# A change to a kernel

A Trainium2 kernel in raw Bass. Each change is traced through the code before it is run; then its result is given, and at the end why.

## The inputs

From the reference program:

~~~python
D_MODEL = 2048
BATCH = 1
SEQ = 256
DEPTH = 1
DEC_BATCH = 8
DEC_SEQ = 4
PAST_LEN = 2048
PAGE_SIZE = 128
N_HEADS = 16
HEAD_DIM = 64
ATTN_WIDTH = N_HEADS * HEAD_DIM
POOL_WIDTH = D_MODEL - ATTN_WIDTH
IN_WIDTH = 3 * ATTN_WIDTH + POOL_WIDTH
POOL_WINDOWS = (2, 4, 8, 16)
N_POOL_GROUPS = len(POOL_WINDOWS)
POOL_GROUP_WIDTH = POOL_WIDTH // N_POOL_GROUPS
POOL_BUF = max(POOL_WINDOWS) - 1
DILATED = ((128, 1), (512, 4), (2048, 16))
MAX_WINDOW = max(w for w, _ in DILATED)
QBLOCK = 128
NUM_BUCKETS = 32
MAX_DISTANCE = MAX_WINDOW
N_GROUPS = 4
EXPERTS_PER_GROUP = 4
N_EXPERTS = N_GROUPS * EXPERTS_PER_GROUP
TOP_K_INNER = 2
D_EXPERT = 512
EPS = 1e-6
SCALE = HEAD_DIM ** -0.5
NEG_INF = -1e30
kernel_name = 'hymba_pool_dilated_hmoe_step'
_drawn_inputs = setup_inputs
def setup_inputs(seed: int = 0) -> dict:
    key = jax.random.key(seed)
    ks = jax.random.split(key, 24)
    win_buf = min(MAX_WINDOW, PAST_LEN)
    nrm = jax.random.normal
    def w(k, shape, fan_in):
        return nrm(k, shape, jnp.float32) * fan_in ** -0.5
    return {
        'x_prompt': nrm(ks[0], (BATCH, SEQ, D_MODEL), jnp.float32),
        'x_sample': nrm(ks[1], (DEC_BATCH, DEC_SEQ, D_MODEL), jnp.float32),
        'cache_k': nrm(ks[2], (DEPTH, DEC_BATCH, win_buf, N_HEADS, HEAD_DIM), jnp.float32),
        'cache_v': nrm(ks[3], (DEPTH, DEC_BATCH, win_buf, N_HEADS, HEAD_DIM), jnp.float32),
        'state_pool': nrm(ks[4], (DEPTH, DEC_BATCH, POOL_BUF, POOL_WIDTH), jnp.float32),
        'rel_bias': 0.5 * nrm(ks[5], (NUM_BUCKETS, N_HEADS), jnp.float32),
        'ln1_w': 1.0 + 0.1 * nrm(ks[6], (DEPTH, D_MODEL), jnp.float32),
        'w_in': w(ks[7], (DEPTH, D_MODEL, IN_WIDTH), D_MODEL),
        'q_norm_w': 1.0 + 0.1 * nrm(ks[8], (DEPTH, HEAD_DIM), jnp.float32),
        'k_norm_w': 1.0 + 0.1 * nrm(ks[9], (DEPTH, HEAD_DIM), jnp.float32),
        'w_pool': w(ks[10], (DEPTH, N_POOL_GROUPS, POOL_GROUP_WIDTH, POOL_GROUP_WIDTH), POOL_GROUP_WIDTH),
        'pool_scale': 1.0 + 0.1 * nrm(ks[11], (DEPTH, POOL_WIDTH), jnp.float32),
        'w_o': w(ks[12], (DEPTH, D_MODEL, D_MODEL), D_MODEL),
        'ln2_w': 1.0 + 0.1 * nrm(ks[13], (DEPTH, D_MODEL), jnp.float32),
        'w_router_group': w(ks[14], (DEPTH, D_MODEL, N_GROUPS), D_MODEL),
        'b_router_group': 0.01 * nrm(ks[15], (DEPTH, N_GROUPS), jnp.float32),
        'w_router_expert': w(ks[16], (DEPTH, D_MODEL, N_EXPERTS), D_MODEL),
        'b_router_expert': 0.01 * nrm(ks[17], (DEPTH, N_EXPERTS), jnp.float32),
        'w_gate': w(ks[18], (DEPTH, N_EXPERTS, D_MODEL, D_EXPERT), D_MODEL),
        'w_up': w(ks[19], (DEPTH, N_EXPERTS, D_MODEL, D_EXPERT), D_MODEL),
        'w_down': w(ks[20], (DEPTH, N_EXPERTS, D_EXPERT, D_MODEL), D_EXPERT),
    }
def setup_inputs(seed=0):
    import zlib
    import numpy as np
    out = dict(_drawn_inputs(seed))
    spreads = {}
    factors = {'q_norm_w': 2.925, 'b_router_group': 64.0, 'b_router_expert': 9.675}
    for name, (base, spread) in spreads.items():
        noise = np.random.default_rng([zlib.crc32(name.encode()), seed]).standard_normal(out[name].shape)
        drawn = base * np.exp(spread * noise) if base else spread * noise
        out[name] = __import__('jax').numpy.asarray(drawn.astype(out[name].dtype))
    for name, factor in factors.items():
        out[name] = (out[name] * factor).astype(out[name].dtype)
    return out
~~~

## The kernel

This version passes the check below. Parts that the changes do not touch are left out, as marked.

~~~python
from contextlib import ExitStack
import math
import numpy as np
import concourse.bass as bass
from concourse import mybir
from concourse.alu_op_type import AluOpType as ALU
F32 = mybir.dt.float32
I32 = mybir.dt.int32
BF16 = mybir.dt.bfloat16
ACT = mybir.ActivationFunctionType
AX = mybir.AxisListType
P = 128
D = 2048
DC = D // P
# ... lines 15 to 17 left out
CHUNKS = [(0, 128), (128, 128), (256, 32)]
H, HD = 16, 64
PAIRS = H // 2
AW = H * HD
PW = D - AW
# ... lines 23 to 28 left out
EPS = 1e-6
# ... lines 30 to 56 left out
def shape_constants():
# ... lines 58 to 104 left out
    for k, (t0, n) in enumerate(CHUNKS):
# ... lines 106 to 112 left out
        self.eng, self.sem, self.n = eng, sem, 0
# ... lines 114 to 129 left out
def build(nc, a, o, ctx):
    def sb(name, shape, dt=F32):
        return ctx.enter_context(nc.sbuf_tensor(name, shape, dt))
    def sem(name):
        return ctx.enter_context(nc.semaphore(name))
    ring = sb("ring", [P, SLOTS, SLOT])
    HT = sb("HT", [P, DC * TOK])
    X = sb("X", [P, 3 * D])
# ... lines 138 to 145 left out
    stat = sb("stat", [P, 160])
    pidx = sb("pidx", [P, 64], I32)
    gates = sb("gates", [P, (NQ + 4) * GV])
    PS = ctx.enter_context(nc.psum_tensor("PS", [P, 8, TILE], F32))
    hT = HT[:, :].rearrange("p (c t) -> p c t", t=TOK)
    x_rows = X[:, :].rearrange("p (c d) -> p c d", d=D)
# ... lines 152 to 159 left out
    relP = small[0:33, 572:588]
    sq_tmp = X[:, 0:2048]
    near_k = X[:, 2048:3072]
    gS = SF[0:H, 0:3, :].rearrange("p a n -> p (a n)")
# ... lines 164 to 181 left out
    T = ring[:, 4, :].rearrange("p (h n) -> p h n", h=H)
    c_one = ring[0:33, 5, 0:384]
    c_pool = ring[:, 5, 0:1792]
    wpool = ring[:, 5, 1792:3840].rearrange("p (g c e) -> p g c e", g=4, c=2)
    x1T = X[:, 0:DC * TOK].rearrange("p (c t) -> p c t", t=TOK)
    route = X[:, 4608:4608 + 653]
    R = X[:, 5264:5264 + 460]
    LG = X[0:20, 5728:5728 + TOK]
    Pm = Z[:, 2048:3200].rearrange("p (c k n) -> p c k n", c=3, k=3)
    GT = gates[:, 0:(NQ + 2) * GV].rearrange("p (n v) -> p n v", v=GV)
    GS = [gates[:, (NQ + 2 + n) * GV:(NQ + 3 + n) * GV] for n in range(2)]
    XG = [X[:, n * D:(n + 1) * D] for n in range(2)]
    HTG = [v.rearrange("p (c t) -> p c t", t=4 * CAP) for v in (HT[:, 0:4096], Z[:, 4096:8192])]
    OUT = [Z[:, 8192 + 2048 * n:10240 + 2048 * n] for n in range(2)]
    SGT = [Z[:, 256 * n:256 * n + 256].rearrange("p (h t) -> p h t", t=P) for n in range(2)]
    SIL, HID = Z[:, 512:1024], Z[:, 1024:1536]
    HIDT = Z[:, 1536:2048].rearrange("p (f t) -> p f t", t=P)
    SR, SG = Z[:, 3200:3456], Z[:, 3456:3712]
    selb = [ranks[:, 2 * P + 12 + 16 * c:2 * P + 28 + 16 * c] for c in range(PASSES)]
    slot_no = route[:, 2 * P + 1:2 * P + 1 + CAP]
    g_scr = nc.dram_tensor("g_scr", (H, 384), F32).ap()
    q_scr = nc.dram_tensor("q_scr", (NS, AW), F32).ap()
    x1_scr = nc.dram_tensor("x1_scr", (TOK, D), F32).ap()
    landed = [sem(f"landed{s}") for s in range(SLOTS)]
    x_in = [sem(f"x_in{k}") for k in range(3)]
    const_in, state_in = sem("const_in"), sem("state_in")
    one_in, keys_in, T_in, pool_in = (sem(n) for n in ("one_in", "keys_in", "T_in", "pool_in"))
    g_stored, x_again, route_in, x1_stored = sem("g_stored"), sem("x_again"), sem("route_in"), sem("x1_stored")
    stored, pstored = sem("stored"), sem("pstored")
# ... lines 211 to 217 stand in the diff
    k_in, q_in = [sem(f"k_in{n}") for n in range(3)], [sem(f"q_in{n}") for n in range(2)]
    q_stored, near_in, k_used, q_zero = sem("q_stored"), sem("near_in"), sem("k_used"), sem("q_zero")
    sTq, sTk, sTq_moved, sTk_moved = (sem(n) for n in ("sTq", "sTk", "sTq_moved", "sTk_moved"))
    kt_turned, ktn, near_done, near_moved, new_done, new_moved = (
        sem(n) for n in ("kt_turned", "ktn", "near_done", "near_moved", "new_done", "new_moved"))
    scored, sm_in, sm_exp, sm_norm, sm_turned, ptn_moved, ptm_moved = (
        sem(n) for n in ("scored", "sm_in", "sm_exp", "sm_norm", "sm_turned", "ptn_moved", "ptm_moved"))
    v_in = [sem(f"v_in{n}") for n in range(2)]
    vn_in, o_zero, o_done, os_moved, sOT, ot_moved = (
        sem(n) for n in ("vn_in", "o_zero", "o_done", "os_moved", "sOT", "ot_moved"))
    d_done, d_moved, y_done, y_moved = (sem(n) for n in ("d_done", "d_moved", "y_done", "y_moved"))
    pT, qk_moved, pS, s_added, p_negmax, p_exp, p_inv, p_norm = (
        sem(n) for n in ("pT", "qk_moved", "pS", "s_added", "p_negmax", "p_exp", "p_inv", "p_norm"))
    pPT, ppt_moved, pO, po_moved = (sem(n) for n in ("pPT", "ppt_moved", "pO", "po_moved"))
    tables_in, down_part = sem("tables_in"), sem("down_part")
    wo_done, wo_moved = sem("wo_done"), sem("wo_moved")
    rl_done, rl_moved, lgT_done, expd = sem("rl_done"), sem("rl_moved"), sem("lgT_done"), sem("expd")
    exp_in, oh_ready, rank_done, pm_ready, idx_done, idx_ready, gates_ready = (
        sem(n) for n in ("exp_in", "oh_ready", "rank_done", "pm_ready", "idx_done", "idx_ready", "gates_ready"))
    idx_copied, pool_turn, rows_ready = sem("idx_copied"), sem("pool_turn"), sem("rows_ready")
    x1_turned, x1_moved = sem("x1_turned"), sem("x1_moved")
    gathered = [sem(f"gathered{n}") for n in range(2)]
    scattered = [sem(f"scattered{n}") for n in range(2)]
    htg_turned, htg_moved, gs_ready, y_init = (sem(n) for n in ("htg_turned", "htg_moved", "gs_ready", "y_init"))
    sr_ready, sgt_done, sgt_moved, sel_ready, erank_done, combined, out_moved = (
        sem(n) for n in ("sr_ready", "sgt_done", "sgt_moved", "sel_ready", "erank_done", "combined", "out_moved"))
    g0_used, u0_used, d0_used = sem("g0_used"), sem("u0_used"), sem("d0_used")
    gate_done, up_done, sil_ready, hid_ready = sem("gate_done"), sem("up_done"), sem("sil_ready"), sem("hid_ready")
    hidT_done, hidT_moved, down_done, out_rows = sem("hidT_done"), sem("hidT_moved"), sem("down_done"), sem("out_rows")
    w_in_t = a["w_in"][0].rearrange("(c p) n -> p c n", p=P)
    w_o_t = a["w_o"][0].rearrange("(c p) n -> p c n", p=P)
    xp_t = a["x_prompt"][0].rearrange("(c p) d -> p c d", p=P)
    xs_t = a["x_sample"].rearrange("b t d -> (b t) d")
    def load_columns(q, w_t, col, par):
        for half in range(2):
            s = 2 * par + half
            q.dma_start(ring[:, s, :].rearrange("p (c n) -> p c n", n=TILE),
                        w_t[:, half * 8:half * 8 + 8, col:col + TILE]).then_inc(landed[s], 16)
    def mid_rows(q, name, b, dst, done):
        q.dma_start(dst, a[name][0, b, PAST - 512:PAST - NEAR].rearrange("(s p) h d -> p s (h d)", p=P)).then_inc(done, 16)
    def far_rows(q, name, b, dst, done):
        src = a[name][0, b, 0:PAST - 512].rearrange("(s x j) h d -> x s j (h d)", j=16, x=32)
        for t in range(DEC_T):
            q.dma_start(dst[t:P:4, :, :], src[:, :, t, :]).then_inc(done, 16)
    def near_rows(q, name, b, dst, done):
# ... lines 263 to 268 stand in the diff
    BASE_WO = [4] * 4
    BASE_MOE = [n + 2 for n in BASE_WO] + [0, 0]
    @block.sync
    def _(sp):
        sp.dma_start(x_rows[:, 0, :], xp_t[:, 0, :]).then_inc(x_in[0], 16)
        sp.dma_start(x_rows[0:NS, 2, :], xs_t).then_inc(x_in[2], 16)
        sp.dma_start(x_rows[:, 1, :], xp_t[:, 1, :]).then_inc(x_in[1], 16)
        sp.dma_start(c_one, a["c_bias"]).then_inc(one_in, 16)
        for par in range(2):
            load_columns(sp, w_in_t, par * TILE, par)
        sp.dma_start(c_keys, a["c_keys"][:, 0:KCOLS]).then_inc(keys_in, 16)
        sp.dma_start(relB[32:41], a["c_keys"][32:41, KCOLS:KCOLS + P]).then_inc(keys_in, 16)
        sp.dma_start(relB[0:32].rearrange("p (b h) -> p b h", h=H),
                     a["small"][0:32, 572:588].unsqueeze(1).to_broadcast([32, DEC_B, H])).then_inc(keys_in, 16)
        def keys(n):
            (far_rows if n % 2 else mid_rows)(sp, "cache_k", n // 2, k_tile[n % 3], k_in[n % 3])
        def queries(b):
            for t in range(DEC_T):
                sp.dma_start(q_tile[b % 2][t:P:4, :],
                             q_scr[b * DEC_T + t:b * DEC_T + t + 1, :].to_broadcast([32, AW])).then_inc(q_in[b % 2], 16)
        keys(0)
        sp.wait_ge(bias_mm, 1)
        keys(1)
        sp.wait_ge(h_turned, 12)
        near_rows(sp, "cache_k", 0, near_k, near_in)
        keys(2)
        sp.wait_ge(q_stored, 16)
        queries(0)
        queries(1)
        for n in range(3, 2 * DEC_B):
            sp.wait_ge(k_used, n - 2)
            if n % 2 == 0 and n > 2:
                queries(n // 2)
            keys(n)
        sp.wait_ge(near_moved, DEC_B)
        sp.wait_ge(z_moved, 3 + 18)
        for t in range(DEC_T):
            sp.dma_start(v_new[32 * t:32 * t + 32, :], z[0:NS, 2, 2 * AW:3 * AW]).then_inc(vn_in, 16)
        def values(b):
            n = b % 2
            near_rows(sp, "cache_v", b, v_tile[n][:, 6, :], v_in[n])
            mid_rows(sp, "cache_v", b, v_tile[n][:, 0:3, :], v_in[n])
            far_rows(sp, "cache_v", b, v_tile[n][:, 3:6, :], v_in[n])
        sp.wait_ge(k_used, 2 * DEC_B - 1)
        sp.dma_start(state, a["state_pool"][0].rearrange("b r n -> (b r) n")).then_inc(state_in, 16)
        sp.wait_ge(k_used, 2 * DEC_B)
        sp.dma_start(c_pool, a["c_pool"]).then_inc(pool_in, 16)
        sp.dma_start(wpool, a["w_pool"][0].rearrange("g (c p) e -> p g c e", p=P)).then_inc(pool_in, 16)
        sp.wait_ge(g_stored, 16)
        sp.dma_start(T, bass.AP(g_scr.tensor, 0, [[1, P], [384, H], [1, 256]])).then_inc(T_in, 16)
        sp.wait_ge(proj_done, 28)
        values(0)
        sp.wait_ge(proj_done, 32)
        values(1)
        for b in range(2, DEC_B):
            sp.wait_ge(o_done, b - 1)
# ... lines 325 to 333 left out
        sp.dma_start(z[:, 0:2, 0:D], xp_t).then_inc(x_again, 16)
        sp.dma_start(z[0:NS, 2, 0:D], xs_t).then_inc(x_again, 16)
# ... lines 336 to 343 left out
        def experts(it, par8):
# ... lines 345 to 351 left out
            def rows(s, w, half):
                for e in range(2):
                    sp.dma_start(ring[:, s + e, :].rearrange("p (f n) -> p f n", n=D),
# ... lines 355 to 381 left out
    def _(pool):
# ... lines 383 to 386 left out
        for n, name in ((1, "k"), (2, "v")):
            if n == 2:
                pool.wait_ge(z_moved, 3 + 18)
# ... lines 390 to 393 left out
        pool.wait_ge(z_moved, 3 + 24)
# ... lines 395 to 408 left out
        def scatter(n, added):
            to = bass.IndirectOffsetOnAxis(ap=pidx[:, 54 + 2 * n:55 + 2 * n], axis=0)
            if added:
                return pool.indirect_dma_start(out=o["y"], out_offset=to, in_=XG[n], in_offset=None,
                                               compute_op=ALU.add)
# ... lines 414 to 432 left out
            stage_rows(n, 0, n, n + 1)
            gather(n)
        pool.wait_ge(y_init, 32)
        pool.wait_ge(idx_ready, 1)
        experts(0)
        experts(1, last=True)
        pool.wait_ge(gathered[0], 16 * 3)
        most = pool.value_load(pidx[0:1, 52:53], min_val=0, max_val=2 * TOK)
        with pool.If(most > P):
            gather(1)
            pool.wait_ge(rows_ready, PASSES)
            with pool.Fori(1, 2 * PASSES) as c:
                with pool.Fori(0, 2) as j:
                    experts(c * 2 + j, added=True)
            for n in range(2):
                pool.wait_ge(gathered[n], 16 * (4 * PASSES + 1))
    @block.scalar
    def _(act):
        act.dma_start(eye2[:, :], a["c_eye"]).then_inc(const_in, 16)
        act.dma_start(small[:, 0:588], a["small"]).then_inc(const_in, 16)
        act.sem_inc(zT_moved, 2)
        act.sem_inc(zT_turned, 2)
        act.wait_ge(root_in, 1)
        act.activation(stat[:, 114:115], stat[:, 3:4], ACT.Square).then_inc(tables_in, 1)
        for k in (0, 2, 1):
            m = CHUNKS[k][1]
            act.wait_ge(x_in[k], 16)
            act.activation(Z[0:m, k * D:(k + 1) * D], x_rows[0:m, k, 0:D], ACT.Square,
# ... lines 461 to 468 stand in the diff
        act.dma_start(g_scr, gS).then_inc(g_stored, 16)
        def block_out(i, q, done, turn0):
            act.wait_ge(done, 8 * i + (q + 1))
            act.wait_ge(zT_turned, 8 * i + (8 * turn0 + q + 1))
            act.activation(zTs[:, q % 2, :], PS[:, q % 2, 0:TOK], ACT.Copy).then_inc(zT_moved, 1)
        def head_roots(w):
            for part in range(2):
                act.wait_ge(root_in, 3 + 2 * w + part)
                v = stat[:, 16:48] if part else stat[0:NS, 48:64]
                act.activation(v, v, ACT.Sqrt).then_inc(roots, 1)
        def near_turned(b):
            for g in range(2):
                act.wait_ge(kt_turned, 2 * b + g + 1)
                act.activation(KT[:, g * TILE:(g + 1) * TILE], PS[:, 6 + g, :], ACT.Copy).then_inc(ktn, 1)
            if b + 1 < DEC_B:
                near_rows(act, "cache_k", b + 1, near_k, near_in)
        def near_scores(b):
            if b == 0:
                act.wait_ge(g_stored, 16)
            act.wait_ge(near_done, b + 1)
# ... lines 489 to 494 stand in the diff
            if q in (3, 7) and i < 3:
                load_columns(act, w_in_t, (2 * i + 2 + q // 7) * TILE, q // 7)
            if q in (4, 7):
                par = q // 7
# ... lines 499 to 505 stand in the diff
                act.wait_ge(sTq, 1)
                act.wait_ge(q_zero, 1)
                for e in range(2):
                    r = slice(64 * e, 64 * e + 64)
                    act.activation(Qall[r].rearrange("p a (b e t) -> p (a b) e t", e=2, t=4)[:, :, e, :],
                                   PS[r, 6, 0:256].rearrange("p (x t) -> p x t", t=4), ACT.Copy).then_inc(sTq_moved, 1)
            if g >= 11 and g % 2 and g < 27:
                near_turned((g - 11) // 2)
            if g >= 12 and g % 2 == 0 and g < 28:
                near_scores((g - 12) // 2)
            if g == 21:
                head_roots(1)
                act.wait_ge(const_in, 32)
                act.activation(stat[:, 112:113], eye[:, 0:1], ACT.Exp).then_inc(tables_in, 1)
            if g == 25:
                act.wait_ge(sTk, 1)
                act.activation(kTn, PS[:, 5, 256:512].rearrange("p (a t) -> p a t", t=NS), ACT.Copy).then_inc(sTk_moved, 1)
            if g == 27:
                act.wait_ge(new_done, 1)
                act.activation(SF[:, 7, :].rearrange("p (b a e) -> p b a e", a=PAIRS, e=2),
                               PS[:, 5, 128:256].rearrange("p (a b e) -> p b a e", b=DEC_B, e=2),
                               ACT.Copy).then_inc(new_moved, 1)
            if g == 29:
                act.wait_ge(tables_in, 2)
                act.wait_ge(sm_in, 4)
                act.activation(Pf, Pf, ACT.Exp).then_inc(sm_exp, 1)
        act.wait_ge(sm_turned, 1)
        act.activation(PTn.rearrange("p b (h t) -> p t b h", t=4),
                       PS[:, 5, :].rearrange("p (t b h) -> p t b h", t=4, h=H), ACT.Copy).then_inc(ptn_moved, 1)
        def heads_turned(i):
            act.wait_ge(pT, i + 1)
            act.activation(qT, PS[:, 6, 0:256], ACT.Copy, scale=SCALE).then_inc(qk_moved, 1)
            act.activation(kT, PS[:, 6, 256:512], ACT.Copy).then_inc(qk_moved, 1)
        def pool_out(k):
            act.wait_ge(y_done, k + 1)
            act.activation(hT[:, 8 + k, :], PS[:, 7, 0:TOK], ACT.Identity, scale=pscale[:, k:k + 1]).then_inc(y_moved, 1)
        heads_turned(0)
        for i in range(PAIRS):
# ... lines 544 to 546 left out
            act.activation(dT[i // 2 % 2][:, i % 2, :], PS[:, 7, 0:TOK], ACT.Copy).then_inc(d_moved, 1)
            act.wait_ge(p_negmax, i + 1)
            for par in range(2):
                for q, (c0, c1) in enumerate(((0, 128), (128, 384))):
                    n = 2 * par + q
                    act.activation(PP[:, par, c0:c1], PP[:, par, c0:c1], ACT.Exp, bias=stat[:, 68 + n:69 + n],
                                   accum_out=stat[:, 76 + n:77 + n]).then_inc(p_exp, 1)
# ... lines 554 to 557 left out
            act.activation(OS, PS[:, 4, 0:256], ACT.Copy).then_inc(os_moved, 1)
            act.wait_ge(pPT, i + 1)
            act.activation(PPT, PS[:, 0:2, 0:384], ACT.Copy).then_inc(ppt_moved, 1)
# ... lines 561 to 563 left out
            act.activation(hT[:, i, 0:SEQ], PS[:, 4, 256:512], ACT.Copy).then_inc(po_moved, 1)
        for k in range(6, 8):
            pool_out(k)
        act.wait_ge(root_in, 7)
        for n in range(4 * 4 + 3):
            if n < 16:
                block_out(n // 8, n % 8, wo_done, 4)
            if n % 4 == 2 and n > 4:
                t = n // 4 - 1
                act.wait_ge(wo_moved, 3 * t + 6)
                for k, (t0, m) in enumerate(CHUNKS):
                    act.activation(z[0:m, k, D + t * TILE:D + (t + 1) * TILE], z[0:m, k, t * TILE:(t + 1) * TILE],
                                   ACT.Square, accum_out=stat[0:m, 96 + 4 * k + t:97 + 4 * k + t]).then_inc(squares, 1)
# ... lines 577 to 580 left out
        act.dma_start(o["y"][0:SEQ, :].rearrange("(c p) d -> p c d", p=P), z[:, 0:2, 0:D]).then_inc(y_init, 16)
        act.dma_start(o["y"][SEQ:TOK, :], z[0:NS, 2, 0:D]).then_inc(y_init, 16)
        act.wait_ge(const_in, 32)
        act.activation(stat[:, 113:114], eye[:, 0:1], ACT.Sqrt).then_inc(tables_in, 1)
        act.wait_ge(root_in, 8)
        act.activation(stat[:, 4:7], stat[:, 4:7], ACT.Sqrt).then_inc(roots, 1)
        act.wait_ge(rl_done, 1)
        act.activation(LG, PS[0:20, 5, 0:TOK], ACT.Copy).then_inc(rl_moved, 1)
# ... lines 589 to 592 left out
        def prepared(n, nth):
            act.wait_ge(sgt_done, nth)
            act.activation(SGT[n], PS[:, 7, 0:256].rearrange("p (h t) -> p h t", t=P), ACT.Copy).then_inc(sgt_moved, 1)
        def experts(it):
            for k in range(4):
                if k % 2:
                    prepared(1 - k // 2, it * 2 + (k // 2 + 2))
                act.wait_ge(gate_done, it * 4 + (k + 1))
                act.activation(SIL, PS[:, 0, :], ACT.Silu).then_inc(sil_ready, 1)
                act.wait_ge(hidT_done, it * 4 + (k + 1))
                act.activation(HIDT, PS[:, 2, :].rearrange("p (f t) -> p f t", t=P), ACT.Copy).then_inc(hidT_moved, 1)
                for q in range(4):
                    if q < 3:
                        act.wait_ge(down_part, it * 12 + (3 * k + q + 1))
                    else:
                        act.wait_ge(down_done, it * 4 + (k + 2))
                    act.activation(OUT[k % 2][:, q * TILE:(q + 1) * TILE], PS[:, 3 + q, :], ACT.Copy).then_inc(out_moved, 1)
        act.wait_ge(x1_stored, 16 * 8)
        act.wait_ge(y_init, 32)
        prepared(0, 1)
        with act.Fori(0, 2) as it:
            experts(it)
        act.wait_ge(idx_ready, 1)
        most = act.value_load(pidx[0:1, 52:53], min_val=0, max_val=2 * TOK)
        with act.If(most > P):
            with act.Fori(1, 2 * PASSES) as c:
                with act.Fori(0, 2) as j:
                    experts(c * 2 + j)
    @block.tensor
    def _(pe):
        def mm(out, lhsT, rhs, start, stop):
            return pe.matmul(out, lhsT, rhs, start=start, stop=stop, skip_group_check=True)
# ... lines 625 to 637 stand in the diff
                c = 4 * g + q
# ... lines 639 to 644 stand in the diff
                pe.wait_ge(zT_moved, 8 * i + (8 * turn0 + q + 3))
                if q % 4 == 0:
                    pe.wait_ge(moved, 6 * i + (3 * (q // 4) + 3))
                for k, (t0, m) in enumerate(CHUNKS):
                    ins = pe.transpose(PS[0:m, 2 + k, (q % 4) * P:(q % 4 + 1) * P], zTs[:, q % 2, t0:t0 + m], eye)
                ins.then_inc(zT_turned, 1)
            pe.wait_ge(zT_moved, 8 * i + (8 * turn0 + q + 1))
            for half in range(2):
                s = 2 * (q // 4) + half
                if q % 4 == 0:
                    pe.wait_ge(landed[s], 16 * i + 16 * (base[s] + 1))
                w = ring[:, s, :].rearrange("p (c n) -> p c n", n=TILE)
                for c in range(8):
                    cc = half * 8 + c
                    ins = mm(PS[:, q % 2, 0:TOK], w[:, c, (q % 4) * P:(q % 4 + 1) * P], hT[:, cc, :],
                             cc == 0, cc == DC - 1)
            ins.then_inc(done, 1)
            if q:
                turn_block(q - 1)
            if q == 7:
                turn_block(7)
        def turn_queries():
            pe.wait_ge(normed, 1)
            for pair in range(PAIRS):
                ins = pe.transpose(PS[:, 6, pair * NS:(pair + 1) * NS], z[0:NS, 2, pair * P:(pair + 1) * P],
                                   eye[0:NS, 0:NS])
            ins.then_inc(sTq, 1)
        def turn_near(b):
            pe.wait_ge(near_in, 16 * (b + 1))
# ... lines 674 to 682 left out
        def near_products(b):
# ... lines 684 to 688 left out
            for pair in range(PAIRS):
                ins = mm(PS[:, 5, pair * 8:pair * 8 + 8], KT[:, pair * P:(pair + 1) * P],
# ... lines 691 to 699 left out
        def new_products():
            pe.wait_ge(near_moved, DEC_B)
            for pair in range(PAIRS):
                for t in range(4):
                    ins = mm(PS[32 * t:32 * t + 32, 5, 128 + pair * H:128 + (pair + 1) * H], kTn[:, pair, :],
                             Qall[:, pair, :].rearrange("p (x t) -> p x t", t=4)[:, :, t], True, True)
            ins.then_inc(new_done, 1)
        def all_scores():
# ... lines 708 to 711 left out
            for n in range(3):
                s0, s1 = 4 * n, min(4 * n + 4, NKEY)
                mm(PS[:, 5 + n, 0:(s1 - s0) * P], relB, c_keys[:, s0 * P:s1 * P], True, False)
                for s in range(s0, s1):
                    ins = mm(PS[:, 5 + n, (s - s0) * P:(s - s0 + 1) * P], SF[:, s, :], eye, False, True)
# ... lines 717 to 723 left out
        for g in range(32):
            column_block(g // 8, g % 8, proj_done, z_moved, [0] * 4, 0)
# ... lines 726 to 739 left out
        def turn_heads(i):
            if i:
                pe.wait_ge(qk_moved, 2 * i)
            for c in range(2):
                mm(PS[:, 6, c * P:(c + 1) * P], z[:, c, i * P:(i + 1) * P], flip, True, True)
# ... lines 745 to 747 left out
        def head_scores(i):
# ... lines 749 to 751 left out
            for c, (k0, k1) in enumerate(((0, 128), (128, 384))):
                for par in range(2):
                    r = slice(64 * par, 64 * par + 64)
                    ins = mm(PS[:, 2 + par, k0:k1], qT[r, c * P:(c + 1) * P], kT[r, 0:k1 - k0], True, True)
            ins.then_inc(pS, 1)
        def windows(i):
# ... lines 758 to 764 left out
            mm(bank[:, 0:256], z[:, 0, u0:u0 + P], c_pool[:, g * 256:(g + 1) * 256], True, False)
            mm(bank[:, 128:256], z[:, 1, u0:u0 + P], c_pool[:, 1024 + g * 128:1152 + g * 128], False, True)
            mm(bank[:, 256:288], state[:, g * GW + ch * P:g * GW + (ch + 1) * P],
               c_pool[0:DEC_B * BUF, 1536 + g * 32:1568 + g * 32], False, False)
            mm(bank[:, 256:288], z[0:NS, 2, u0:u0 + P],
               c_pool[0:NS, 1664 + g * 32:1696 + g * 32], False, True).then_inc(d_done, 1)
        def group_map(k):
# ... lines 772 to 775 left out
            for ch in range(2):
                ins = mm(PS[:, 7, 0:TOK], wpool[:, g, ch, eh * P:(eh + 1) * P], dT[g % 2][:, ch, :], ch == 0, ch == 1)
            ins.then_inc(y_done, 1)
        def outputs(b, slots):
            for s in slots:
                probs = PTn[:, b, :] if s == 6 else v_probs(s, b)
                values = v_new if s == 7 else v_tile[b % 2][:, s, :]
                for j in range(4):
                    ins = mm(PS[32 * j:32 * j + H, 4, 0:256], probs[:, j * H:(j + 1) * H],
# ... lines 785 to 788 left out
        pe.wait_ge(z_moved, 3 + 24)
# ... lines 790 to 794 left out
        for i in range(PAIRS):
# ... lines 796 to 814 left out
            for par in range(2):
                for n in range(3):
                    ins = mm(PS[:, par, n * P:(n + 1) * P], PP[:, par, n * P:(n + 1) * P], flip, True, True)
# ... lines 818 to 827 left out
            for par in range(2):
                v0 = 2 * AW + i * P + 64 * par
                mm(PS[64 * par:64 * par + 64, 4, 256:512], z[:, 0, v0:v0 + 64], PPT[:, par, 0:256], True, False)
                ins = mm(PS[64 * par:64 * par + 64, 4, 384:512], z[:, 1, v0:v0 + 64], PPT[:, par, 256:384], False, True)
# ... lines 832 to 837 left out
        def x1_block(c):
# ... lines 839 to 841 left out
            for k, (t0, m) in enumerate(CHUNKS):
                ins = pe.transpose(PS[:, 6 + c % 2, t0:t0 + m], z[0:m, k, c * P:(c + 1) * P], eye[0:m, 0:m])
            ins.then_inc(x1_turned, 1)
        def router_block(c):
            pe.wait_ge(x1_moved, c + 1)
            ins = mm(PS[0:20, 5, 0:TOK], wr[:, c, :], x1T[:, c, :], c == 0, c == DC - 1)
# ... lines 848 to 857 left out
        for k, (t0, m) in enumerate(CHUNKS):
# ... lines 859 to 863 left out
        for n, parts in enumerate((((tri, 0),), ((ones, 0), (tri, 1)), ((ones, 0), (ones, 1), (tri, 2)),
                                   ((ones, 0), (ones, 1), (ones, 2)))):
            for q, (m, k) in enumerate(parts):
                ins = mm(PS[:, 7, 4 * n:4 * n + 4], m, oh[k], q == 0, q == len(parts) - 1)
        ins.then_inc(rank_done, 1)
        def pass_table(c, bank, at, col0, n_col):
            for k in range(3):
                ins = mm(PS[:, bank, at + n_col * c:at + n_col * (c + 1)], Pm[:, c, k, :],
                         R[:, col0 + n_col * k:col0 + n_col * (k + 1)], k == 0, k == 2)
            ins.then_inc(idx_done, 1)
        def expert_ranks(c, ready):
            pe.wait_ge(sel_ready, ready)
            ins = mm(PS[:, 3, 128 + 16 * c:144 + 16 * c], tri, selb[c], True, True)
            if c == 0:
                ins = mm(PS[:, 3, 176:192], ones, selb[c], True, True)
# ... lines 879 to 884 left out
        def select(n, j, bank):
            for i in range(2):
                c = 2 * j + i
                ins = mm(PS[:, bank, 256 * i:256 * i + 256], XG[n][:, c * P:(c + 1) * P], SR, True, True)
# ... lines 889 to 893 left out
        def experts(it):
            def up(k, bank, s, w_half, nth, done):
# ... lines 896 to 898 left out
                for c in range(8):
                    cc = w_half * 8 + c
                    for e in range(2):
                        col = (2 * (k % 2) + e) * CAP
                        ins = mm(PS[64 * e:64 * e + 64, bank, :], HTG[k // 2][:, cc, col:col + CAP], w[e][:, c, :],
# ... lines 904 to 910 left out
            def down(k, half):
# ... lines 912 to 918 left out
                w = [ring[:, s + e, :].rearrange("p (f n) -> p f n", n=D) for e in range(2)]
                for g in range(8):
                    f, q = (g % 2, g // 2) if half else (g // 4, g % 4)
                    ff = half * 2 + f
                    for e in range(2):
                        ins = mm(PS[64 * e:64 * e + 64, 3 + q, :], HIDT[:, ff, 64 * e:64 * e + 64],
# ... lines 925 to 936 left out
            def combine(n):
                pe.wait_ge(sgt_moved, it * 2 + (n + 1))
                for q in range(4):
# ... lines 940 to 944 left out
                    for h in range(2):
                        ins = mm(PS[:, 7 if q % 2 else 2, :], SGT[n][:, h, :], OUT[h][:, q * TILE:(q + 1) * TILE],
# ... lines 947 to 978 left out
        pe.wait_ge(gathered[0], 16)
        pe.wait_ge(sr_ready, 1)
        for j in range(8):
            if j >= 4:
                pe.wait_ge(htg_moved, j - 3)
            select(0, j, FIRST_BANKS[j % 4])
        pe.wait_ge(gates_ready, 1)
        pass_table(0, 4, 128, 232, 16)
        pe.wait_ge(gates_ready, 2)
        pe.wait_ge(htg_moved, 5)
        turn_gates()
        with pe.Fori(0, 2) as it:
            experts(it)
        pe.wait_ge(idx_ready, 1)
        most = pe.value_load(pidx[0:1, 52:53], min_val=0, max_val=2 * TOK)
        with pe.If(most > P):
            for c in range(1, PASSES):
                pe.wait_ge(pm_ready, 3 * c + 3)
                pass_table(c, 4, 64, 292, 12)
                pass_table(c, 3, 64, 364, 16)
                pass_table(c, 4, 128, 232, 16)
                expert_ranks(c, c + 2)
            with pe.Fori(1, 2 * PASSES) as c:
                with pe.Fori(0, 2) as j:
                    experts(c * 2 + j)
    @block.vector
    def _(dve):
        steps = Steps(dve, dve_step)
# ... lines 1007 to 1029 stand in the diff
            m, k0, k1, s0 = PARTS[part]
            nk = k1 - k0
            v = z[0:m, k0:k1, w * AW:(w + 1) * AW]
            tmp = sq_tmp[0:m, 0:nk * AW]
            sums = stat[0:m, s0:s0 + nk * H]
            did(dve.tensor_tensor(tmp.rearrange("p (c n) -> p c n", n=AW), v, v, ALU.mult))
            settle()
            did(dve.tensor_reduce(sums, tmp.rearrange("p (s d) -> p s d", d=HD), AX.X, ALU.add))
            settle()
            dve.tensor_scalar(sums, sums, 1.0 / HD, EPS, ALU.mult, ALU.add).then_inc(root_in, 1)
        def head_norm(w, part):
            m, k0, k1, s0 = PARTS[part]
            nk = k1 - k0
            v4 = z[0:m, k0:k1, w * AW:(w + 1) * AW].rearrange("p c (h d) -> p c h d", d=HD)
            sums = stat[0:m, s0:s0 + nk * H]
            wide = qkw[0:m, w, :].unsqueeze(1).unsqueeze(1).to_broadcast([m, nk, H, HD])
            dve.wait_ge(roots, 2 + 2 * w + part)
            did(dve.reciprocal(sums, sums))
            settle()
            if w == 0 and part == 0:
                did(dve.tensor_scalar(sums, sums, SCALE, None, ALU.mult))
                settle()
            did(dve.tensor_tensor(v4, v4, sums.rearrange("p (c h) -> p c h", h=H).unsqueeze(3).to_broadcast(
                [m, nk, H, HD]), ALU.mult))
            settle()
            dve.tensor_tensor(v4, v4, wide, ALU.mult).then_inc(normed, 1)
        def step(ins):
            did(ins)
            settle()
        def scores(n):
# ... lines 1060 to 1063 left out
            step(dve.tensor_tensor(tile, tile, q_tile[b % 2].unsqueeze(1).to_broadcast([P, SLOT3, AW]), ALU.mult))
            s0 = 8 if n % 2 else 4
            dve.tensor_reduce(SF[:, s0:s0 + SLOT3, b * H:(b + 1) * H], tile.rearrange("p s (h d) -> p s h d", d=HD),
                              AX.X, ALU.add).then_inc(k_used, 1)
        dve.wait_ge(z_moved, 3 + 6)
# ... lines 1069 to 1072 left out
        for n in range(2 * DEC_B):
            if n == 8:
                dve.wait_ge(z_moved, 3 + 12)
# ... lines 1076 to 1084 left out
        part4 = stat[:, 116:132].rearrange("p (t n) -> p t n", n=4)
        most4 = stat[:, 132:136]
# ... lines 1087 to 1099 left out
        for n in range(4):
            did(dve.tensor_reduce(part4[:, :, n], by_step(Pf, n), AX.X, ALU.add))
        settle()
        step(dve.tensor_reduce(most4, part4, AX.X, ALU.add))
        step(dve.reciprocal(most4, most4))
        for n in range(4):
            dve.tensor_tensor(by_step(Pf, n), by_step(Pf, n), wide4(n), ALU.mult).then_inc(sm_norm, 1)
        for n, (bank, c0, s0, ns, own) in enumerate(((6, 0, 0, 3, own4), (6, 384, 3, 1, own32), (7, 0, 4, 3, own4))):
            dve.wait_ge(sm_turned, bank - 4)
            dve.tensor_tensor(PTm[:, s0:s0 + ns, :, :].rearrange("p s b (h t) -> p (s b h) t", t=4),
                              PS[:, bank, c0:c0 + ns * P].unsqueeze(2).to_broadcast([P, ns * P, 4]),
                              own.unsqueeze(1).to_broadcast([P, ns * P, 4]), ALU.mult).then_inc(ptm_moved, 1)
        dve.wait_ge(z_moved, 3 + 24)
        dve.memset(PS[:, 4, 0:256], 0.0).then_inc(o_zero, 1)
        dve.wait_ge(T_in, 16)
        for i in range(PAIRS):
            dve.wait_ge(pS, i + 1)
            for c0, c1, t0 in ((0, 128, 128), (128, 384, 0)):
                dve.tensor_tensor(PP[:, :, c0:c1], PS[:, 2:4, c0:c1], T[:, 2 * i:2 * i + 2, t0:t0 + c1 - c0],
                                  ALU.add).then_inc(s_added, 1)
            dve.wait_ge(s_added, 2 * i + 2)
            for q, (c0, c1) in enumerate(((0, 128), (128, 384))):
                did(dve.tensor_reduce(stat[:, 84 + q:87 + q:2], PP[:, :, c0:c1], AX.X, ALU.max))
            settle()
            dve.tensor_scalar(stat[:, 68:72], stat[:, 84:88], -1.0, None, ALU.mult).then_inc(p_negmax, 1)
            dve.wait_ge(p_exp, 4 * i + 4)
            dve.reciprocal(stat[:, 88:92], stat[:, 76:80]).then_inc(p_inv, 1)
            dve.wait_ge(p_inv, i + 1)
            for q, (c0, c1) in enumerate(((0, 128), (128, 384))):
                dve.tensor_tensor(PP[:, :, c0:c1], PP[:, :, c0:c1],
                                  stat[:, 88 + q:91 + q:2].unsqueeze(2).to_broadcast([P, 2, c1 - c0]),
                                  ALU.mult).then_inc(p_norm, 1)
# ... lines 1132 to 1141 left out
        dve.memset(stat[:, 96:108], 1.0).then_inc(root_in, 1)
# ... lines 1143 to 1145 left out
        for n in range(DC + 5):
            if n in (4, 8, 12, 16):
                t = n // 4 - 1
                dve.wait_ge(zT_turned, 32 + 4 * t + 6)
                for k, (t0, m) in enumerate(CHUNKS):
                    xt = z[0:m, k, t * TILE:(t + 1) * TILE]
                    dve.tensor_tensor(xt, PS[0:m, 2 + k, :], xt, ALU.add).then_inc(wo_moved, 1)
            if n >= 5:
                c = n - 5
                dve.wait_ge(x1_turned, c + 1)
                dve.tensor_scalar(x1T[:, c, :], PS[:, 6 + c % 2, 0:TOK], ln2T[:, c:c + 1], None,
                                  ALU.mult).then_inc(x1_moved, 1)
        dve.wait_ge(squares, 3 + 12)
        did(dve.tensor_reduce(stat[:, 0:3], stat[:, 96:108].rearrange("p (k t) -> p k t", t=4), AX.X, ALU.add))
        settle()
        dve.tensor_scalar(stat[:, 4:7], stat[:, 0:3], 1.0 / D, EPS, ALU.mult, ALU.add).then_inc(root_in, 1)
        step(dve.memset(R, 0.0))
        dve.wait_ge(roots, 6)
        step(dve.reciprocal(stat[:, 8:11], stat[:, 4:7]))
# ... lines 1165 to 1168 left out
        for k, (t0, m) in enumerate(CHUNKS):
            did(dve.scalar_tensor_tensor(L[0:m, k, :], PS[0:m, 6, 20 * k:20 * k + 20], stat[0:m, 8 + k:9 + k],
                                         rb[0:m], ALU.mult, ALU.add))
# ... lines 1172 to 1181 left out
        def first_of(dst, src, most):
            step(dve.tensor_tensor(dst, src, wide(most), ALU.is_equal))
            step(dve.tensor_tensor(dst, dst, order, ALU.mult))
# ... lines 1185 to 1188 left out
        dve.tensor_tensor(oh, oh, valid.to_broadcast([P, 3, 4]), ALU.mult).then_inc(oh_ready, 1)
# ... lines 1190 to 1195 left out
        did(dve.tensor_tensor(rh[:, :, 0:4], oh, tokens.to_broadcast([P, 3, 4]), ALU.mult))
        did(dve.tensor_copy(rh[:, :, 4:8], oh))
        did(dve.tensor_tensor(rh[:, :, 8:12], oh, wide(stat[:, 8:11].unsqueeze(2)), ALU.mult))
        dve.wait_ge(rank_done, 1)
        step(dve.tensor_tensor(rank, PS[:, 7, 0:12].rearrange("p (k n) -> p k n", n=4), oh, ALU.mult))
        did(dve.tensor_reduce(R[:, 224:225], PS[:, 7, 12:16], AX.X, ALU.max))
        step(dve.tensor_reduce(pos, rank, AX.X, ALU.add))
# ... lines 1203 to 1208 left out
        def rows_of(c):
            got, miss = R[:, 328 + 12 * c:340 + 12 * c], R[:, 208 + 4 * c:212 + 4 * c]
            step(dve.tensor_copy(got, PS[:, 4 if c else 6, 64 + 12 * c:76 + 12 * c]))
            step(dve.tensor_scalar(miss, got[:, 4:8], -1.0, 1.0, ALU.mult, ALU.add))
            step(dve.tensor_scalar(miss, miss, spare[:, 0:1], None, ALU.mult))
            step(dve.tensor_tensor(miss, miss, got[:, 0:4], ALU.add))
# ... lines 1215 to 1221 left out
        def ranks_of(c):
            ahead = GT[:, 8 * c:8 * c + 4, 5:9]
            step(dve.scalar_tensor_tensor(ahead, PS[:, 3, 128 + 16 * c:144 + 16 * c].rearrange("p (g v) -> p g v", v=4),
                                          1.0, selb[c].rearrange("p (g v) -> p g v", v=4), ALU.add, ALU.mult))
            did(dve.tensor_scalar(GT[:, 8 * c + 4:8 * c + 8, 5:9], ahead, -1.0 * CAP, None, ALU.add))
# ... lines 1227 to 1236 left out
        step(dve.tensor_tensor(leg, le[:, :, 0:4], wide(oh[:, :, 0:1]), ALU.mult))
        for g in range(1, 4):
            step(dve.tensor_tensor(work, le[:, :, 4 * g:4 * g + 4], wide(oh[:, :, g:g + 1]), ALU.mult))
            step(dve.tensor_tensor(leg, leg, work, ALU.add))
        step(dve.tensor_reduce(m1, leg, AX.X, ALU.max))
        first_of(top, leg, m1)
        step(dve.tensor_scalar(work, top, NEG, None, ALU.mult))
        step(dve.tensor_tensor(leg, leg, work, ALU.add))
# ... lines 1245 to 1247 left out
        step(dve.tensor_tensor(leg, top, work, ALU.add))
        rs = R[:, 364:412].rearrange("p (k g v) -> p k g v", g=NG, v=4)
        for g in range(NG):
            did(dve.tensor_tensor(rs[:, :, g, :], leg, wide(oh[:, :, g:g + 1]), ALU.mult))
        settle()
        dve.memset(stat[:, 111:112], 0.0).then_inc(sel_ready, 1)
# ... lines 1254 to 1259 left out
        for v in range(4):
            ins = dve.tensor_scalar(SR[:, CAP * v:CAP * (v + 1)], slot_no, GT[:, 0, 5 + v:6 + v], GT[:, 0, 4:5],
                                    ALU.is_equal, ALU.mult)
# ... lines 1263 to 1265 left out
        def pair_out(n, j, bank):
            dve.tensor_tensor(HTG[n][:, 2 * j:2 * j + 2, :], PS[:, bank, :].rearrange("p (c t) -> p c t", c=2),
                              ln2T[:, 2 * j:2 * j + 2].unsqueeze(2).to_broadcast([P, 2, 4 * CAP]),
                              ALU.mult).then_inc(htg_moved, 1)
        dve.wait_ge(expd, 2)
        step(dve.tensor_reduce(m1, expg, AX.X, ALU.add))
        step(dve.tensor_scalar(tmp3, ge, 1.0, None, ALU.add))
        step(dve.tensor_tensor(m1, m1, tmp3, ALU.mult))
        step(dve.reciprocal(m1, m1))
        step(dve.tensor_tensor(m2, m1, ge, ALU.mult))
        step(dve.tensor_tensor(gate4, top, wide(m1), ALU.mult))
        step(dve.tensor_tensor(work, work, wide(m2), ALU.mult))
        step(dve.tensor_tensor(gate4, gate4, work, ALU.add))
        rg = R[:, 232:280].rearrange("p (k g v) -> p k g v", g=NG, v=4)
        for g in range(NG):
            did(dve.tensor_tensor(rg[:, :, g, :], gate4, wide(oh[:, :, g:g + 1]), ALU.mult))
        settle()
        dve.memset(stat[:, 110:111], 0.0).then_inc(gates_ready, 1)
# ... lines 1284 to 1288 left out
        for v in range(4):
            did(dve.tensor_scalar(SG[:, CAP * v:CAP * (v + 1)], slot_no, GT[:, 0, 5 + v:6 + v], GT[:, 0, v:v + 1],
                                  ALU.is_equal, ALU.mult))
        settle()
        dve.memset(stat[:, 110:111], 0.0).then_inc(gates_ready, 1)
        dve.sem_inc(out_rows, 4)
        step(dve.tensor_scalar(R[:, 225:226], R[:, 225:226], 1.0 * P / CAP, None, ALU.mult))
# ... lines 1296 to 1300 left out
        def experts(it, added=False):
            def places(n):
                dve.tensor_copy(GS[1 - n].unsqueeze(1), GT[:, bass.ds(it * 2 + (n + 1), 1), :]).then_inc(gs_ready, 1)
                dve.wait_ge(gs_ready, it * 2 + (n + 1))
                for v in range(4):
                    dve.tensor_scalar(SR[:, CAP * v:CAP * (v + 1)], slot_no, GS[1 - n][:, 5 + v:6 + v],
                                      GS[1 - n][:, 4:5], ALU.is_equal, ALU.mult)
                    ins = dve.tensor_scalar(SG[:, CAP * v:CAP * (v + 1)], slot_no, GS[1 - n][:, 5 + v:6 + v],
                                            GS[1 - n][:, v:v + 1], ALU.is_equal, ALU.mult)
# ... lines 1310 to 1313 left out
            def hidden(k):
                dve.wait_ge(sil_ready, it * 4 + (k + 1))
                dve.wait_ge(up_done, it * 4 + (k + 2))
                dve.tensor_tensor(HID, SIL, PS[:, 1, :], ALU.mult).then_inc(hid_ready, 1)
            def rows_out(n):
                for q in range(4):
# ... lines 1320 to 1323 left out
                    else:
                        dve.tensor_tensor(v, PS[:, 7 if q % 2 else 2, :], v, ALU.add).then_inc(out_rows, 1)
# ... lines 1326 to 1350 left out
_OUTS = [("y", (TOK + P, D)), ("k_prompt", (1, 1, SEQ, H, HD)), ("v_prompt", (1, 1, SEQ, H, HD)),
         ("pool_prompt", (1, 1, BUF, PW)), ("k_sample", (1, DEC_B, DEC_T, H, HD)),
         ("v_sample", (1, DEC_B, DEC_T, H, HD)), ("pool_sample", (1, DEC_B, BUF, PW))]
# ... lines 1354 to 1370 left out
def kernel(**inputs):
# ... lines 1372 to 1389 left out
    return (y[0:SEQ].reshape(1, SEQ, D), y[SEQ:TOK].reshape(DEC_B, DEC_T, D),
            r["out_k_prompt"], r["out_v_prompt"], r["out_pool_prompt"],
            r["out_k_sample"], r["out_v_sample"], r["out_pool_sample"])
~~~

## The check

Each version is built for the chip and then run in the instruction-level simulator with its race detector on. The run must end, and the outputs must be finite and agree with the reference within bounds. A version can fail by a data race, a semaphore race, a deadlock, NaN or inf, wrong values, a read of memory that it has not written, or a refusal by the build. The simulator fills memory that was never written with NaN and refuses most reads of bytes that still belong to an earlier tile. The race detector takes semaphore waits and drains, with what follows from them, as order. Queue order serves between TensorE's matmuls and transposes, except in the row-tile case below; on another engine it does not order a compute instruction's write after an earlier compute instruction's read, whatever the distance. It also counts as data races, when nothing orders them, two engines on one PSUM bank and 32-partition quadrant, reads included; two matmuls from different row tiles of one tiling mode into one bank and quadrant; and two Pool instructions in which different Q7 cores both read or both write the same 16 partitions, the cores being counted from each operand's start partition. A wait on an engine's compute instruction covers its earlier compute instructions. Most reads of SBUF or PSUM bytes last written under another tensor's name are refused, padding included.

## Change 1, to the kernel above

~~~diff
--- before.py
+++ after.py
@@ -211,7 +211,7 @@
     dve_step, act_step = sem("dve_step"), sem("act_step")
     squares, root_in, roots = sem("squares"), sem("root_in"), sem("roots")
     h_turned, h_moved = sem("h_turned"), sem("h_moved")
-    rms_ready, h_rows = sem("rms_ready"), [sem(f"h_rows{k}") for k in range(3)]
+    rms_ready = sem("rms_ready")
     bias_mm, g_ready = sem("bias_mm"), sem("g_ready")
     proj_done, z_moved, zT_moved, zT_turned = (sem(n) for n in ("proj_done", "z_moved", "zT_moved", "zT_turned"))
     normed = sem("normed")
@@ -263,6 +263,7 @@
         q.dma_start(dst, a[name][0, b, PAST - NEAR:PAST].rearrange("p h d -> p (h d)")).then_inc(done, 16)
     def k_landed(n):
         return sum(64 if m % 2 else 16 for m in range(n % 3, n + 1, 3))
+    ORDER = (0, 2, 1)
     TURN_BANKS = (6, 7, 0, 1)
     FIRST_BANKS = (7, 0, 1, 2)
     block = ctx.enter_context(nc.Block())
@@ -461,8 +462,6 @@
                            accum_out=stat[0:m, k:k + 1]).then_inc(squares, 1)
         act.wait_ge(root_in, 2)
         act.activation(stat[:, 4:7], stat[:, 4:7], ACT.Sqrt).then_inc(roots, 1)
-        act.wait_ge(rms_ready, 1)
-        act.activation(x_rows[:, 1, :], x_rows[:, 1, :], ACT.Identity, scale=stat[:, 9:10]).then_inc(h_rows[1], 1)
         act.wait_ge(bias_mm, 1)
         act.activation(gS, PS[0:H, 5, 0:384], ACT.Copy).then_inc(g_ready, 1)
         act.wait_ge(g_ready, 1)
@@ -489,6 +488,7 @@
             act.activation(SF[:, 0:4, b * H:(b + 1) * H], PS[:, 5, 0:64].rearrange("p (h t) -> p t h", t=4),
                            ACT.Copy).then_inc(near_moved, 1)
         act.sem_inc(z_moved, 3)
+        act.wait_ge(rms_ready, 1)
         for g in range(32):
             i, q = g // 8, g % 8
             block_out(i, q, proj_done, 0)
@@ -499,7 +499,7 @@
                 act.wait_ge(zT_turned, 8 * i + (4 * par + 6))
                 for k, (t0, m) in enumerate(CHUNKS):
                     act.activation(z[0:m, k, (2 * i + par) * TILE:(2 * i + par + 1) * TILE],
-                                   PS[0:m, 2 + k, :], ACT.Copy).then_inc(z_moved, 1)
+                                   PS[0:m, 2 + k, :], ACT.Identity, scale=stat[0:m, 8 + k:9 + k]).then_inc(z_moved, 1)
             if g == 8:
                 head_roots(0)
             if g == 10:
@@ -625,13 +625,11 @@
         for s in (up_done, d0_used, down_done):
             pe.sem_inc(s, 1)
         pe.wait_ge(const_in, 32)
-        pe.wait_ge(one_in, 16)
-        mm(PS[0:H, 5, 0:384], relP, c_one, True, True).then_inc(bias_mm, 1)
         for n in range(12):
-            k, g = n // 4, n % 4
+            k, g = ORDER[n // 4], n % 4
             m = CHUNKS[k][1]
             if g == 0:
-                pe.wait_ge(h_rows[k], 1)
+                pe.wait_ge(x_in[k], 16)
             if n >= 4:
                 pe.wait_ge(h_moved, n - 3)
             for q in range(4):
@@ -639,6 +637,8 @@
                 ins = pe.transpose(PS[:, TURN_BANKS[n % 4], q * m:(q + 1) * m], x_rows[0:m, k, c * P:(c + 1) * P],
                                    eye[0:m, 0:m])
             ins.then_inc(h_turned, 1)
+        pe.wait_ge(one_in, 16)
+        mm(PS[0:H, 5, 0:384], relP, c_one, True, True).then_inc(bias_mm, 1)
         pe.wait_ge(h_moved, 12)
         def column_block(i, q, done, moved, base, turn0):
             def turn_block(q):
@@ -1007,23 +1007,18 @@
         did, settle = steps.did, steps.settle
         dve.sem_inc(wo_moved, 3)
         dve.memset(stat[:, 0:4], 1.0).then_inc(root_in, 1)
-        dve.wait_ge(squares, 3)
-        dve.tensor_scalar(stat[:, 4:7], stat[:, 0:3], 1.0 / D, EPS, ALU.mult, ALU.add).then_inc(root_in, 1)
-        dve.wait_ge(roots, 1)
-        dve.reciprocal(stat[:, 8:11], stat[:, 4:7]).then_inc(rms_ready, 1)
-        dve.wait_ge(rms_ready, 1)
-        for k in (0, 2):
-            m = CHUNKS[k][1]
-            dve.tensor_scalar(x_rows[0:m, k, :], x_rows[0:m, k, :], stat[0:m, 8 + k:9 + k], None,
-                              ALU.mult).then_inc(h_rows[k], 1)
         for n in range(12):
-            k, g = n // 4, n % 4
+            k, g = ORDER[n // 4], n % 4
             t0, m = CHUNKS[k]
             dve.wait_ge(h_turned, n + 1)
             dve.tensor_tensor(hT[:, 4 * g:4 * g + 4, t0:t0 + m],
                               PS[:, TURN_BANKS[n % 4], 0:4 * m].rearrange("p (c t) -> p c t", c=4),
                               ln1T[:, 4 * g:4 * g + 4].unsqueeze(2).to_broadcast([P, 4, m]),
                               ALU.mult).then_inc(h_moved, 1)
+        dve.wait_ge(squares, 3)
+        dve.tensor_scalar(stat[:, 4:7], stat[:, 0:3], 1.0 / D, EPS, ALU.mult, ALU.add).then_inc(root_in, 1)
+        dve.wait_ge(roots, 1)
+        dve.reciprocal(stat[:, 8:11], stat[:, 4:7]).then_inc(rms_ready, 1)
         dve.memset(Qall, 0.0).then_inc(q_zero, 1)
         PARTS = ((NS, 2, 3, 48), (P, 0, 2, 16))
         def head_squares(w, part):
~~~

### Trace

1. The diff, hunk by hunk.
 - Semaphores: the list `h_rows` goes; `rms_ready` stays.
 - Helpers: `ORDER = (0, 2, 1)` is added, a Python tuple.
 - Scalar, start: the wait on `rms_ready` and the Identity scaling of `x_rows[:, 1, :]` (X columns 2048:4096) go.
 - Scalar, before the 32 blocks: `act.wait_ge(rms_ready, 1)` is added.
 - Scalar, z copy: Copy from `PS[0:m, 2 + k, :]` becomes Identity with `scale=stat[0:m, 8 + k:9 + k]`.
 - Tensor: the bias matmul (bank 5, `one_in`, `bias_mm`) moves behind the 12 transpose groups. These take chunks in `ORDER` and wait on `x_in[k]` in place of `h_rows[k]`.
 - Vector: the RMS chain on stat 0:11 moves behind the 12 `hT` moves, and the scaling of `x_rows` chunks 0 and 2 goes.

2. Is the arithmetic still the same? Before, hT held x times rms times ln1. Now it holds x times ln1, from raw `x_rows`. The projection is linear, so each token's result lacks only that token's factor. After `turn_block` the tokens are the partitions of banks 2 to 4: chunk k has rows 0:m. The new scale is a [m, 1] column, `8 + k`, of the same partitions. For k=0 it is stat column 8, for k=1 column 9, for k=2 column 10 with m=32. ACTIVATE computes func(scale * in + bias), so Identity with a pointer scale gives the product. The copies cover `(2 * i + par) * TILE` for i 0..3 and par 0..1, which is all 4096 columns. No printed consumer takes the projection from zTs except the transpose. This closes for values.

3. Who writes stat 8:11 before the Scalar read? `dve.reciprocal(stat[:, 8:11], stat[:, 4:7]).then_inc(rms_ready, 1)`, and Scalar waits for that before g=0. Rows 32:128 of column 2 come from the memset to 1.0, so they are finite. The memset of stat 0:4 precedes the accumulator outputs through `act.wait_ge(root_in, 1)`. The reciprocal follows `roots` 1, and the Sqrt follows `root_in` 2. The Scalar read directly after the wait has its order.

4. Do the new waits form a cycle? Tensor, n=0: k=0, waits `x_in[0]` at 16 and writes bank 6. n=3 writes bank 1. n=4: k=2, waits `x_in[2]` and `h_moved` 1, then bank 6 again. n=8: k=1, waits `x_in[1]` and `h_moved` 5. n=11 waits `h_moved` 8. Vector at n waits `h_turned` n+1, so it trails Tensor and never needs anything beyond it. After n=11 Tensor waits `one_in` 16, a load that SP issues without a wait in front, then gives `bias_mm` 1. SP waits `bias_mm` 1 before `keys(1)`; the transposes need no load behind that point. Scalar waits `bias_mm` after the Sqrt, and Vector's RMS chain needs only `squares` 3, `roots` 1 and the h moves. No cycle.

5. PSUM banks. Group n+4 reuses the bank of group n after `h_moved` n+1, so the Vector read of the bank has ended. k=2 writes 4 * 32 = 128 columns and Vector reads `0:4 * m` = 128. k=1 writes and reads 512. Bank 5 holds 384 columns of fp32, under the 512 of a bank, and no transpose group uses it. The first projection matmuls in banks 0 and 1 wait `h_moved` 12. Closed.

6. `c_one` lies in ring slot 5. SP's `keys(1)` waits on `bias_mm` 1, which now comes later but still follows the only read of `c_one`. The g_scr path on Scalar keeps its waits on `bias_mm` and `g_ready`. Closed.

7. Every removed wait carried an order; which of them still matter? The old chain was: Scalar Square of all three chunks gives `squares` 3; Vector waits on it; `rms_ready`; the scalings give `h_rows[k]`; Tensor waits on those before its transposes; the last transposes give `h_turned` 12. So `h_turned` 12 implied that Scalar had finished its Square reads of X. The new chain is `x_in[k]`, a transpose, `h_turned`, `h_moved`. Nothing of it comes from a Scalar instruction after the Squares.

8. Who relies on `h_turned` 12? SP:
 `sp.wait_ge(h_turned, 12)`
 `near_rows(sp, "cache_k", 0, near_k, near_in)`
 with `near_k = X[:, 2048:3072]`. That is a DMA write of 128 partitions by 1024 columns. `x_rows[:, 1, :]` is X[:, 2048:4096]. Scalar reads it in the third trip of `for k in (0, 2, 1)`:
 `act.activation(Z[0:m, k * D:(k + 1) * D], x_rows[0:m, k, 0:D], ACT.Square, ...).then_inc(squares, 1)`.
 The bytes X[:, 2048:3072] are therefore read by Scalar and written by SP's DMA.

9. Does another edge put that Square in front of the DMA? SP's earlier waits: `bias_mm` 1, from Tensor, then `h_turned` 12. Tensor's waits before `h_turned` 12: `const_in` 32, from two DMAs issued by Scalar ahead of all Squares; `x_in[0]`, `x_in[2]`, `x_in[1]`, from SP's loads; `h_moved` up to 8, from Vector; no other. Vector before those moves: `dve.sem_inc(wo_moved, 3)`, the memset to `root_in`, and waits on `h_turned`. Its wait on `squares` 3 stands after the loop now. `bias_mm` adds only `one_in`. The Squares' only increments are to `squares`, and its waiter is Vector, past the point. The edge runs the other way too weakly: Scalar's wait on `bias_mm` 1 comes behind the Squares and orders nothing before them. So no path exists from the third Square to the near_k DMA.

10. Does timing in practice rescue it? The detector takes order from waits and drains, not from elapsed time. Scalar queue order says nothing about an SP DMA, and the engines run independently and synchronize only through semaphores, as the Trainium skill's "Trainium Architecture — The Big Picture" states. The write after read stays unordered on every schedule.

11. Other places that leaned on the chain. Vector's `sq_tmp` write to X[:, 0:2048] comes after `z_moved` 9, whose Scalar increments follow the Squares on a strict FIFO and after `rms_ready`, itself after `squares` 3; it closes. Scalar's z writes into Z follow its own Square outputs through `rms_ready`, which rests on `squares` 3. `keys(2)` also follows `h_turned` 12, but the place of `k_tile[2]` is in lines left out, so nothing is claimed. Scalar's later near_rows calls come after `rms_ready`.

12. Weighing: values, waits and banks hold. The fault is the lost order between the Scalar Square read of `x_rows[:, 1, :]` and SP's DMA into `near_k`, certain by the printed lines since all code of the engines up to that point is shown. A hang or wrong value would need something not found. The forecast is a data race reported in SBUF, on X columns 2048:3072.

Verdict before the run: it fails with a data race (chance of passing: 4 in 100).

### Result

The version failed with a data race.

~~~text
RaceCondition: Single-core race (core 0)
WRITE(X) without proper synchronization with prior op READ(X) which is Activation instruction #6, but this WRITE is only synchronized with Activation instructions through #0. The current op is SDMA packets on HWDGE queue of SP (qSPDynamicHW) engines 0,1,2,3,4,5,6,7,8,9,10,11,12,13,14,15 (#16 on engine 0).
Prior Instruction I-839 : ACT Activation wait:S[x_in1]>=16 out=[dt.float32@Z_set+2048:[[12288, 128], [1, 2048]], dt.float32@stat_set+1:[[160, 128], [1, 1]]] in=[dt.float32@X_set+2048:[[6144, 128], [1, 2048]], 0, 1, 0] func=ActivationFunctionType.Square  update:S[squares]++1
Current Instruction I-70 :  SP DMACopy wait:S[h_turned]>=12 out=[dt.float32@X_set+2048:[[6144, 128], [1, 1024]]] in=[dt.float32@in_cache_k_set+1966080:[[1024, 128], [1, 1024]]] queue=qSPDynamicHW mode=Copy oob_is_err=True cce_op=AluOpType.bypass single_packet=False ant_dge_precooked=True  update:S[near_in]+=16
~~~

## Trying a fix

Steps 8 and 9 found this fault: I-839 is the Square on `x_in1` reading X from column 2048, and I-70 is SP's `near_in` load, held only by `h_turned` 12. SP must also wait for `squares` 3, placed so that `keys(2)` is covered too.

~~~diff
--- before.py
+++ after.py
@@ -292,4 +292,5 @@
         keys(1)
         sp.wait_ge(h_turned, 12)
+        sp.wait_ge(squares, 3)
         near_rows(sp, "cache_k", 0, near_k, near_in)
         keys(2)
~~~

The third Square makes `squares` 3, so both following loads come after all reads of X and writes of Z by the Squares. Those Squares need only `x_in` and `root_in` 1, so no cycle arises. Later `squares` increments follow the first three in order, so the added wait should bring no semaphore race. The remaining risk is another lost order in left-out lines, hidden by the first race; it weighs little. Chance of passing: 88 in 100.

The patched version passed the check.

The run confirms that waiting for `squares` 3 removes the reported race without a deadlock; the patched version was not run on a chip. The patch cures the fault and gives up only the overlap of SP's following loads with the Squares. "held only by `h_turned` 12" is too narrow: SP also waits for `bias_mm` 1, which carries no Square. Whether `keys(2)` needed the new wait was not tested alone.

## Why change 1 failed

The rule is the check's: semaphore waits and drains count as order. Before the change the transposes waited for `h_rows[k]`, which rested on `squares` 3, so their last signal covered every Square.

The Trainium skill's "Trainium Architecture — The Big Picture" calls unsynced access a real hazard. A chip could therefore sum cache rows into chunk 1's RMS statistic; whether timing hides that was not run.

The trace in hindsight. The forecast was right. Steps 7 to 9 decided it, and they hold. Step 11 left `keys(2)` open because the place of `k_tile` is not printed; in the patched version `keys(2)` stands behind the new wait too. That pass also settles, for the simulator, the scale on `z`, the reordered banks and the absence of a cycle. The trace named no second fault, and none showed.

To carry over. When a change drops a wait from a chain of producers, list every later wait, on any engine or queue, that drew its order from that chain, and check each buffer reuse behind it, above all a DMA that overwrites an input which a removed link had shown to be fully read.
